# Down projection reworked so that every two weight steps share one PSUM accumulation, with four down-weight buffers

A Trainium2 kernel in raw Bass, reviewed for correctness before it was run.

## The reference

~~~python
import math
import jax, jax.numpy as jnp
from jax import lax
import numpy as np
D_MODEL = 1024
BATCH = 1
SEQ = 1024
DEPTH = 1
DEC_BATCH = 8
DEC_SEQ = 16
PAST_LEN = 256
CHUNK = 64
RET_HEADS = 8
RET_DK = 64
RET_DV = 64
ATT_HEADS = 8
ATT_KV_HEADS = 2
ATT_HD = 64
IDX_HEADS = 8
IDX_DIM = 64
TOPK_MAX = 256
N_BUCKETS = 32
MAX_DISTANCE = 128
D_FF = 4 * D_MODEL
Q_BLOCK = 128
ROPE_BASE = 10000.0
EPS = 1e-6
RET_W = RET_HEADS * RET_DV
ATT_W = ATT_HEADS * ATT_HD
MIX_W = RET_W + ATT_W
SPLIT_SIZES = [RET_HEADS * RET_DK, RET_HEADS * RET_DK, RET_W, RET_W,
               ATT_W, ATT_KV_HEADS * ATT_HD, ATT_KV_HEADS * ATT_HD,
               IDX_HEADS * IDX_DIM, IDX_DIM, IDX_HEADS]
D_IN = sum(SPLIT_SIZES)
SPLIT_OFFSETS = [int(o) for o in np.cumsum(SPLIT_SIZES)[:-1]]
kernel_name = "hybrid_retention_dsa_stream_step"
def rms_norm(x, gain):
    xf = x.astype(jnp.float32)
    y = xf * lax.rsqrt(jnp.mean(xf * xf, axis=-1, keepdims=True) + EPS)
    return (y * gain.astype(jnp.float32)).astype(x.dtype)
def head_norm(x):
    xf = x.astype(jnp.float32)
    return xf * lax.rsqrt(jnp.mean(xf * xf, axis=-1, keepdims=True) + EPS)
def rotary(x, pos):
    half = x.shape[-1] // 2
    inv = ROPE_BASE ** (-jnp.arange(half, dtype=jnp.float32) / half)
    ang = pos.astype(jnp.float32)[:, None] * inv[None, :]
    cos = jnp.cos(ang)[:, None, :]
    sin = jnp.sin(ang)[:, None, :]
    x1, x2 = x[..., :half], x[..., half:]
    return jnp.concatenate([x1 * cos - x2 * sin, x2 * cos + x1 * sin], axis=-1).astype(x.dtype)
def retention_log_decay():
    h = jnp.arange(RET_HEADS, dtype=jnp.float32)
    return jnp.log(1.0 - jnp.exp2(-5.0 - h))
def retention_chunks(q, k, v, s0):
    C = q.shape[2]
    log_g = retention_log_decay()
    pos = jnp.arange(C, dtype=jnp.float32)
    dist = jnp.abs(pos[:, None] - pos[None, :])
    d_intra = jnp.exp(log_g[:, None, None] * dist)
    scores = jnp.einsum('bnihd,bnjhd->bnhij', q, k) * d_intra
    o = jnp.einsum('bnhij,bnjhe->bnihe', scores, v)
    k_dec = jnp.exp(log_g[None, :] * (C - 1 - pos)[:, None])
    u = jnp.einsum('bnjhd,bnjhe->nbhde', k * k_dec[..., None], v).astype(jnp.float32)
    g_chunk = jnp.exp(log_g * C)[None, :, None, None]
    def step(r, u_n):
        return g_chunk * r + u_n, r
    s_final, r_before = lax.scan(step, s0.astype(jnp.float32), u)
    q_dec = jnp.exp(log_g[None, :] * (pos + 1.0)[:, None])
    o = o + jnp.einsum('bnihd,nbhde->bnihe', q * q_dec[..., None], r_before)
    return o, s_final
def retention_mixer(q, k, v, g, pos, s0, chunk):
    B, T = q.shape[0], q.shape[1]
    nc = T // chunk
    q = rotary(q, pos)
    k = rotary(k, pos) * (RET_DK ** -0.5)
    o, s_new = retention_chunks(q.reshape(B, nc, chunk, RET_HEADS, RET_DK),
                                k.reshape(B, nc, chunk, RET_HEADS, RET_DK),
                                v.reshape(B, nc, chunk, RET_HEADS, RET_DV), s0)
    o = head_norm(o.reshape(B, T, RET_HEADS, RET_DV))
    o = (jax.nn.silu(g.astype(jnp.float32)) * o).astype(v.dtype)
    return o.reshape(B, T, RET_W), s_new
def t5_bucket(rel):
    half = N_BUCKETS // 2
    max_exact = half // 2
    ret = jnp.where(rel > 0, half, 0)
    n = jnp.abs(rel)
    nf = jnp.maximum(n, 1).astype(jnp.float32)
    large = max_exact + (jnp.log(nf / max_exact) / math.log(MAX_DISTANCE / max_exact)
                         * (half - max_exact)).astype(jnp.int32)
    large = jnp.minimum(large, half - 1)
    return ret + jnp.where(n < max_exact, n, large)
def sparse_attend(q, qi, w, q_pos, k, v, ki, rel_bias, n_sel):
    B, Tq, H, HD = q.shape
    L, KV = k.shape[1], k.shape[2]
    R = H // KV
    k_pos = jnp.arange(L, dtype=jnp.int32)
    idx = jax.nn.relu(jnp.einsum('bqhd,bsd->bqhs', qi, ki).astype(jnp.float32) * (IDX_DIM ** -0.5))
    score = jnp.einsum('bqhs,bqh->bqs', idx, w.astype(jnp.float32) * (IDX_HEADS ** -0.5))
    admissible = (k_pos[None, :] // CHUNK) <= (q_pos[:, None] // CHUNK)
    score = jnp.where(admissible[None], score, -jnp.inf)
    sel_score, sel = lax.top_k(score, n_sel)
    valid = jnp.isfinite(sel_score)
    gather = jax.vmap(lambda a, i: a[i])
    k_sel = gather(k, sel)
    v_sel = gather(v, sel)
    qg = q.reshape(B, Tq, KV, R, HD)
    logits = jnp.einsum('bqgrd,bqkgd->bqgrk', qg, k_sel).astype(jnp.float32) * (HD ** -0.5)
    rel = sel - q_pos[None, :, None]
    bias = rel_bias.astype(jnp.float32)[t5_bucket(rel)]
    bias = bias.reshape(B, Tq, n_sel, KV, R).transpose(0, 1, 3, 4, 2)
    logits = jnp.where(valid[:, :, None, None, :], logits + bias, -jnp.inf)
    p = jax.nn.softmax(logits, axis=-1)
    out = jnp.einsum('bqgrk,bqkgd->bqgrd', p.astype(v.dtype), v_sel)
    return out.reshape(B, Tq, H * HD)
def hybrid_layer(x, ret_s0, past_k, past_v, past_ki, w_in, w_out, w_up, w_down,
                 g_pre_mix, g_post_mix, g_pre_ffn, g_post_ffn, rel_bias):
    B, T, _ = x.shape
    P = past_k.shape[1]
    pos = P + jnp.arange(T, dtype=jnp.int32)
    a = rms_norm(x, g_pre_mix)
    proj = a @ w_in
    rq, rk, rv, rg, aq, ak, av, iq, ik, iw = jnp.split(proj, SPLIT_OFFSETS, axis=-1)
    chunk = min(CHUNK, T)
    o_ret, s_new = retention_mixer(rq.reshape(B, T, RET_HEADS, RET_DK), rk.reshape(B, T, RET_HEADS, RET_DK),
                                   rv.reshape(B, T, RET_HEADS, RET_DV), rg.reshape(B, T, RET_HEADS, RET_DV),
                                   pos, ret_s0, chunk)
    ak = ak.reshape(B, T, ATT_KV_HEADS, ATT_HD)
    av = av.reshape(B, T, ATT_KV_HEADS, ATT_HD)
    k_all = jnp.concatenate([past_k.astype(ak.dtype), ak], axis=1)
    v_all = jnp.concatenate([past_v.astype(av.dtype), av], axis=1)
    ki_all = jnp.concatenate([past_ki.astype(ik.dtype), ik], axis=1)
    L = k_all.shape[1]
    n_sel = min(TOPK_MAX, L // 4)
    aq = aq.reshape(B, T, ATT_HEADS, ATT_HD)
    iq = iq.reshape(B, T, IDX_HEADS, IDX_DIM)
    if T > Q_BLOCK and T % Q_BLOCK == 0:
        nb = T // Q_BLOCK
        blk = lambda t: jnp.moveaxis(t.reshape((B, nb, Q_BLOCK) + t.shape[2:]), 1, 0)
        pos_b = pos.reshape(nb, Q_BLOCK)
        o_att = lax.map(lambda args: sparse_attend(args[0], args[1], args[2], args[3],
                                                   k_all, v_all, ki_all, rel_bias, n_sel),
                        (blk(aq), blk(iq), blk(iw), pos_b))
        o_att = jnp.moveaxis(o_att, 0, 1).reshape(B, T, ATT_W)
    else:
        o_att = sparse_attend(aq, iq, iw, pos, k_all, v_all, ki_all, rel_bias, n_sel)
    mix = jnp.concatenate([o_ret.astype(x.dtype), o_att.astype(x.dtype)], axis=-1) @ w_out
    h = x + rms_norm(mix, g_post_mix)
    f = rms_norm(h, g_pre_ffn) @ w_up
    f = jnp.square(jax.nn.relu(f)) @ w_down
    y = h + rms_norm(f, g_post_ffn)
    return y, s_new, ak, av, ik
def setup_inputs(seed: int = 0) -> dict:
    key = jax.random.key(seed)
    ks = jax.random.split(key, 16)
    nrm = lambda k, shape, s: jax.random.normal(k, shape, jnp.float32) * s
    return {
        "x_prompt": nrm(ks[0], (BATCH, SEQ, D_MODEL), 1.0),
        "x_sample": nrm(ks[1], (DEC_BATCH, DEC_SEQ, D_MODEL), 1.0),
        "state_ret": nrm(ks[2], (DEPTH, DEC_BATCH, RET_HEADS, RET_DK, RET_DV), 1.0),
        "cache_k": nrm(ks[3], (DEPTH, DEC_BATCH, PAST_LEN, ATT_KV_HEADS, ATT_HD), 1.0),
        "cache_v": nrm(ks[4], (DEPTH, DEC_BATCH, PAST_LEN, ATT_KV_HEADS, ATT_HD), 1.0),
        "cache_kidx": nrm(ks[5], (DEPTH, DEC_BATCH, PAST_LEN, IDX_DIM), 1.0),
        "w_in": nrm(ks[6], (DEPTH, D_MODEL, D_IN), D_MODEL ** -0.5),
        "w_out": nrm(ks[7], (DEPTH, MIX_W, D_MODEL), MIX_W ** -0.5),
        "w_up": nrm(ks[8], (DEPTH, D_MODEL, D_FF), D_MODEL ** -0.5),
        "w_down": nrm(ks[9], (DEPTH, D_FF, D_MODEL), D_FF ** -0.5),
        "g_pre_mix": 1.0 + nrm(ks[10], (DEPTH, D_MODEL), 0.05),
        "g_post_mix": 1.0 + nrm(ks[11], (DEPTH, D_MODEL), 0.05),
        "g_pre_ffn": 1.0 + nrm(ks[12], (DEPTH, D_MODEL), 0.05),
        "g_post_ffn": 1.0 + nrm(ks[13], (DEPTH, D_MODEL), 0.05),
        "rel_bias": nrm(ks[14], (N_BUCKETS, ATT_HEADS), 0.5),
    }
def reference(x_prompt, x_sample, state_ret, cache_k, cache_v, cache_kidx,
              w_in, w_out, w_up, w_down, g_pre_mix, g_post_mix, g_pre_ffn, g_post_ffn, rel_bias):
    Bp = x_prompt.shape[0]
    empty_kv = jnp.zeros((Bp, 0, ATT_KV_HEADS, ATT_HD), x_prompt.dtype)
    empty_ki = jnp.zeros((Bp, 0, IDX_DIM), x_prompt.dtype)
    zero_state = jnp.zeros((Bp, RET_HEADS, RET_DK, RET_DV), jnp.float32)
    yp, ys = x_prompt, x_sample
    sp_l, kp_l, vp_l, ip_l = [], [], [], []
    ss_l, ks_l, vs_l, is_l = [], [], [], []
    for l in range(DEPTH):
        lw = (w_in[l], w_out[l], w_up[l], w_down[l], g_pre_mix[l], g_post_mix[l],
              g_pre_ffn[l], g_post_ffn[l], rel_bias)
        yp, sp, kp, vp, ip = hybrid_layer(yp, zero_state, empty_kv, empty_kv, empty_ki, *lw)
        ys, ss, k_s, v_s, i_s = hybrid_layer(ys, state_ret[l], cache_k[l], cache_v[l], cache_kidx[l], *lw)
        sp_l.append(sp); kp_l.append(kp); vp_l.append(vp); ip_l.append(ip)
        ss_l.append(ss); ks_l.append(k_s); vs_l.append(v_s); is_l.append(i_s)
    return (yp, ys,
            jnp.stack(sp_l), jnp.stack(kp_l), jnp.stack(vp_l), jnp.stack(ip_l),
            jnp.stack(ss_l), jnp.stack(ks_l), jnp.stack(vs_l), jnp.stack(is_l))
_drawn_inputs = setup_inputs
def setup_inputs(seed=0):
    import zlib
    import numpy as np
    out = dict(_drawn_inputs(seed))
    spreads = {}
    factors = {}
    for name, (base, spread) in spreads.items():
        noise = np.random.default_rng([zlib.crc32(name.encode()), seed]).standard_normal(out[name].shape)
        drawn = base * np.exp(spread * noise) if base else spread * noise
        out[name] = __import__('jax').numpy.asarray(drawn.astype(out[name].dtype))
    for name, factor in factors.items():
        out[name] = (out[name] * factor).astype(out[name].dtype)
    return out
~~~

## The kernel before

This version passed the check below.

Parts that the change does not touch are left out, as marked.

~~~python
from collections import namedtuple
from contextlib import ExitStack
import concourse.bass as bass
from concourse import mybir
from concourse.alu_op_type import AluOpType as ALU
import numpy as np
ACT = mybir.ActivationFunctionType
AX = mybir.AxisListType
F32 = mybir.dt.float32
F32R = mybir.dt.float32r
I32 = mybir.dt.int32
F16 = mybir.dt.float16
BF16 = mybir.dt.bfloat16
P = 128
D = 1024
DC = D // P
SEQ, STREAMS, NEW, PAST = 1024, 8, 16, 256
PT = SEQ // P
TILES = PT + 1
TOK = TILES * P
HEADS, HD = 8, 64
PAIRS = HEADS // 2
KV = 2
CHUNK = 64
TOPK, TOPK_S = 256, (PAST + NEW) // 4
LS = PAST + NEW
BUCKETS, MAX_DIST = 32, 128
DFF = 4 * D
EPS = 1e-6
O_RQ, O_AQ, O_AK, O_IQ, O_IK, D_IN = 0, 2048, 2560, 2816, 3328, 3400
FB = 256
FC = FB // P
STEPS = DFF // FB
GT = 384
GROUPS = TOK // GT
KH = DC // 2
HT = SEQ // 2
OUTSIDE = float(np.float32(-3.0e38))
MASKED = 1.0e30
HIGHEST = 3.0e38
TOEP = 400
Z_COLS = 392
SELECTED = [2, 3, 4, PT, 5, 6, 7]
MASK_ORDER = [3, 0, 1, 2, 4, 5, 6]
BY_DVE = 4
Q_ORDER = [PT] + list(range(PT))
BIT_STEPS, RANK_STEPS = 32, 11
RANK_FROM = 34
CLASS_ORDER = [4, 5, 6, 0, 1, 2, 3]
def constants():
# ... lines 51 to 55 left out
    pos = np.concatenate([np.arange(SEQ), PAST + np.tile(np.arange(NEW), STREAMS)]).astype(f)
# ... lines 57 to 113 left out
def hybrid_layer_kernel(nc, a, o):
# ... lines 115 to 126 left out
    mix = nc.dram_tensor("mix_scratch", [TOK, D], F32, kind="Internal").ap()
    hres = nc.dram_tensor("h_scratch", [TOK, D], F32, kind="Internal").ap()
    f_d = nc.dram_tensor("f_scratch", [STEPS, P, FC, TOK], F32, kind="Internal").ap()
    aq_d = nc.dram_tensor("aq_scratch", [TOK, 4 * P], F32, kind="Internal").ap()
    iw_d = nc.dram_tensor("iw_scratch", [P, HEADS], F32, kind="Internal").ap()
    toep_d = nc.dram_tensor("toeplitz_scratch", [HEADS, NEW, TOEP + 1], F32, kind="Internal").ap()
    with ExitStack() as top:
        sems, sem_scope = {}, [top.enter_context(ExitStack())]
        def sem(name):
            if name not in sems:
                sems[name] = sem_scope[-1].enter_context(nc.semaphore(name))
            return sems[name]
        def alloc(ctx, name, shape, dt=F32):
            return ctx.enter_context(nc.sbuf_tensor(name, shape, dt))
# ... lines 141 to 163 left out
        with ExitStack() as banks:
            bank = lambda name, n: banks.enter_context(nc.psum_tensor(name, [P, n], F32))
# ... lines 166 to 232 left out
RING = 12
STREAM_START, STREAM_GAP = 2, 6
class WeightRing:
    def __init__(self, nc, ctx, sem, w_in, stage, spare):
# ... lines 237 to 260 left out
        self.hi = ctx.enter_context(nc.sbuf_tensor("w_hi", [P, RING, 512], F32R))
        self.lo = ctx.enter_context(nc.sbuf_tensor("w_lo", [P, RING, 512], F32R))
# ... lines 263 to 312 left out
def three_products(nc, out, lhs, rhs, first, last, onto=False):
    nc.tensor.matmul(out, lhs[0], rhs[0], start=first, stop=False, skip_group_check=onto)
    nc.tensor.matmul(out, lhs[0], rhs[1], start=False, stop=False, skip_group_check=onto)
    return nc.tensor.matmul(out, lhs[1], rhs[0], start=False, stop=last, skip_group_check=onto)
def split_points(first, units):
    plan = {u: [] for u in range(units)}
    for c in range(4):
# ... lines 320 to 322 left out
def index_block(nc, a, x_p, x_s, rows, sem, ident, a_tile, ring, akT, x, score, iw_d, toep_d, caches):
    ck_pf, cv_pf, ci_pf, ck_sf, cv_sf, ci_sf = caches
    QT = list(range(2, PT)) + [PT]
    NQ = len(QT)
# ... lines 327 to 329 left out
    NU = len(units)
# ... lines 331 to 336 left out
    with ExitStack() as ctx:
        sb = lambda n, s, dt=F32: ctx.enter_context(nc.sbuf_tensor(n, s, dt))
        with ExitStack() as early:
            eb = lambda n, s, dt=F32: early.enter_context(nc.sbuf_tensor(n, s, dt))
# ... lines 341 to 355 left out
        pj = [ctx.enter_context(nc.psum_tensor(f"ix_pj{i}", [P, 512], F32)) for i in range(2)]
        tq = [ctx.enter_context(nc.psum_tensor(f"ix_tq{i}", [P, 512], F32)) for i in range(2)]
        ix = [ctx.enter_context(nc.psum_tensor(f"ix_ps{i}", [P, 512], F32)) for i in range(3)]
        sm = ctx.enter_context(nc.psum_tensor("ix_sum", [P, 512], F32))
# ... lines 360 to 427 left out
        def _(act):
# ... lines 429 to 507 left out
            for n in range(NQ + 1):
                for c in range(DC):
# ... lines 510 to 513 left out
                    for j in group(n, c):
                        w = units[j][3]
                        act.wait_ge(scored, j + 1)
                        if j >= 3:
                            act.wait_ge(added, j - 2)
                        nc.scalar.activation(rl[:, j % 3, 0:w], ix[j % 3][:, 0:w], ACT.Relu,
                                             scale=float(HD ** -0.5)).then_inc(relued, 1)
# ... lines 521 to 565 left out
        def _(dve):
# ... lines 567 to 578 left out
            def rows_lo(t):
                for k in range(2):
                    dve.wait_ge(hi_done, 2 * t + k + 1)
                    chunks = slice(4 * k, 4 * k + 4)
                    nc.vector.tensor_tensor(a_tile(1, t)[:, chunks],
                                            xbank[2 * (t % 2) + k][:].rearrange("p (c n) -> p c n", c=4),
                                            a_tile(0, t)[:, chunks].bitcast(F32), ALU.subtract).then_inc(lo_done, 1)
            def keys_lo(t):
                dve.wait_ge(z_kept, t + 1)
                k = slice(t * P, (t + 1) * P)
                nc.vector.tensor_tensor(ikT[1][:, k], tq[t % 2][:, P:2 * P], ikT[0][:, k].bitcast(F32),
                                        ALU.subtract).then_inc(z_kept_lo, 1)
            dve.wait_ge(norm_in, 32)
            scale(0)
# ... lines 593 to 606 left out
            def low(n):
                dve.wait_ge(q_hi, n + 1)
                nc.vector.tensor_tensor(qs[:, n % 2, :, 1],
                                        pj[(TILES + n) % 2][:].rearrange("p (h d) -> p h d", h=HEADS),
                                        qs[:, n % 2, :, 0].bitcast(F32), ALU.subtract).then_inc(q_lo, 1)
            def past_low(s):
                dve.wait_ge(p_kept, s + 1)
                nc.vector.tensor_tensor(kiT[1][:, s % 2, 0:PAST], tq[s % 2][:, 0:PAST],
                                        kiT[0][:, s % 2, 0:PAST].bitcast(F32), ALU.subtract).then_inc(p_kept_lo, 1)
            for n in range(NQ + 1):
                for c in range(DC):
                    if n == NQ and c >= DC - 2:
                        past_low(c - DC + 2)
                    for j in group(n, c):
# ... lines 621 to 623 left out
                        if h == 0:
                            nc.vector.tensor_scalar(acc, r, iw[:, t, h:h + 1], None, ALU.mult).then_inc(added, 1)
                        else:
                            dve.wait_ge(added, j)
                            nc.vector.scalar_tensor_tensor(acc, r, iw[:, t, h:h + 1], acc,
                                                           ALU.mult, ALU.add).then_inc(added, 1)
                if group(n, DC - 1):
                    t = QT[n - 2]
                    dve.wait_ge(added, group(n, DC - 1)[-1] + 1)
                    nc.vector.memset(score[t][0:CHUNK, P * (t + 1) - CHUNK:P * (t + 1)],
                                     OUTSIDE).then_inc(s_copied, 1)
# ... lines 635 to 653 left out
        def _(pe):
# ... lines 655 to 673 left out
            for t in range(TILES):
# ... lines 675 to 679 left out
                for c in range(DC):
# ... lines 681 to 688 left out
                    if t == TILES - 1 and c < DC - 1:
                        mm.then_inc(ring.used, 1)
                mm.then_inc(proj, 1)
                if t == 0:
# ... lines 693 to 715 left out
            for n in range(NQ + 1):
# ... lines 717 to 722 left out
                for c in range(DC):
                    if n < NQ:
# ... lines 725 to 731 left out
                        elif n == NQ - 1:
                            mm.then_inc(ring.used, 1)
                    if c == 2 and n >= 1:
                        turn_queries(n - 1)
# ... lines 736 to 768 left out
def retention_programs(nc, ctx, wide, narrow, a, sem, ident, a_tile, ring, score, spare, mix, aq_d, st_p, st_s):
    NR = PAIRS * TILES
    NT = NR + TILES
    FIRST = 2
    sb = lambda n, s, dt=F32: ctx.enter_context(nc.sbuf_tensor(n, s, dt))
# ... lines 774 to 819 left out
    NA = ns - BY_DVE
# ... lines 821 to 825 left out
    def sync_first(sp):
# ... lines 827 to 838 left out
        LOADS = (0, 1, 4, 6)
# ... lines 840 to 1015 left out
    def vector(dve):
# ... lines 1017 to 1042 left out
        def settle_bit(i):
            counted(i + 1)
            nc.vector.tensor_tensor(c_diff[:].bitcast(F32), c_sum[:], goal[:, 0, :],
                                    ALU.subtract).then_inc(sl_diff, 1)
            dve.wait_ge(sl_diff, i + 1)
            dve.wait_ge(sl_set, 1 if i == 0 else 2)
# ... lines 1049 to 1097 left out
        def classify(m):
            cells = score[SELECTED[CLASS_ORDER[m]]][:]
            dve.wait_ge(sl_above, m + 1)
            dve.wait_ge(sl_side, m + 1)
            nc.vector.tensor_tensor(cells, above[m % 2][:, 0:cells.shape[1]], cells, ALU.subtract).then_inc(sl_class, 1)
        def settle_rank(i):
            counted(BIT_STEPS + i + 1)
# ... lines 1105 to 1228 left out
    def tensor(pe):
# ... lines 1230 to 1286 left out
        for i in range(NT):
# ... lines 1288 to 1290 left out
            for c in range(DC):
# ... lines 1292 to 1297 left out
                if i < NR and t == TILES - 1 and c < DC - 1:
                    mm.then_inc(ring.used, 1)
                if c == DC - 1:
                    mm.then_inc(proj, 1)
# ... lines 1302 to 1316 left out
def attention_programs(nc, ctx, wide, narrow, a, sem, ident, ring, mask_out, aq_d, akT, mask, toep_d, spare, bias_s, mix, ck_pf, cv_pf, cv_s,
                    w_out, w_mix, w_raw):
    NU = PT * HEADS
    NS = STREAMS
    KTS = [(0, P), (P, P), (2 * P, NEW)]
    sb = lambda n, s, dt=F32: ctx.enter_context(nc.sbuf_tensor(n, s, dt))
# ... lines 1323 to 1344 left out
    with ExitStack() as streams_only:
        fold = streams_only.enter_context(nc.sbuf_tensor("fold", [P, STREAMS, P], F32R))
        mask_s = streams_only.enter_context(nc.sbuf_tensor("mask_s", [P, LS], F32R))
        vnew = streams_only.enter_context(nc.sbuf_tensor("vnew", [NEW, STREAMS, P], F32))
# ... lines 1349 to 1471 left out
    def scalar(act):
# ... lines 1473 to 1505 left out
        def exps(u):
# ... lines 1507 to 1510 left out
            L = P * (t + 1)
# ... lines 1512 to 1538 left out
    def vector(dve):
        def logits_s(s):
# ... lines 1541 to 1545 left out
            nc.vector.tensor_tensor_reduce(ps[:, s % 2], bank_of("logits", s)[:, 0:LS], bias_s[:], 0.125, HIGHEST,
                                           ALU.add, ALU.min, mns[:, s:s + 1]).then_inc(s_lg, 1)
        def invert_s(s):
            dve.wait_ge(s_exp, s + 1)
# ... lines 1550 to 1558 left out
        def logits(u):
            nonlocal far
            t, h = head(u)
            L = P * (t + 1)
# ... lines 1563 to 1596 left out
        def lower_queries(n):
            for p in pieces_of(n):
# ... lines 1599 to 1603 left out
                if pieces_of(n).index(p) < 2:
                    high = out
                nc.vector.tensor_tensor(out, src, high.bitcast(F32), ALU.subtract).then_inc(q_lo, 1)
        for u in range(NU + 3):
            for n in queries_at(u):
# ... lines 1609 to 1624 left out
    def gpsimd(pool):
        for t in range(PT):
# ... lines 1627 to 1639 left out
            for c in range(2 * (t - 3), 2 * (t - 2)) if 3 <= t < PT - 1 else ():
                pool.wait_ge(w_hi, c + 1)
                nc.gpsimd.tensor_tensor(w_mix[1][:, c], w_raw[:, c % 2], w_mix[0][:, c].bitcast(F32),
                                        ALU.subtract).then_inc(w_lo, 1)
    def tensor(pe):
        readers = dict(keys=k_kept, logits=s_lg, probs=p_kept, turned=s_kept, out=s_o)
# ... lines 1646 to 1703 left out
        def qk_u(u):
# ... lines 1705 to 1707 left out
            L = P * (t + 1)
# ... lines 1709 to 1760 left out
SLOTS = 10
A21, A22, S1, S2, S4, S3 = 4, 5, 6, 7, 8, 9
SPLITS = 8
FIRST_ORDER, ORDER = [0, 1, 2, 3, 6, 7, 4, 5], list(range(SPLITS))
# ... lines 1765 to 1768 left out
class Room:
    def __init__(self, nc, stage, under):
# ... lines 1771 to 1778 left out
        self.xo = both("xo", 49152, [P, DC, P])
        self.x_sum = at("x_sum", 57344, [P, 4, KH, HT])
        self.raw_u = at("raw_u", 90112, [P, DC, FB])
        self.wu = both("wu", 98304, [P, SLOTS, KH, P])
        self.w_sum = at("w_sum", 139264, [P, 4, KH, P])
        hi, lo = 98304, 98304 + 20480
        slot = 2048
        self.h = at("ob_h", hi + 2 * slot, [P, 2, D])
        self.x = at("ob_x", lo + 2 * slot, [P, 2, D])
        self.mT = [at("ob_mT_hi", hi + S1 * slot, [P, DC, P], F32R), at("ob_mT_lo", lo + S1 * slot, [P, DC, P], F32R)]
        self.g1, self.junk = at("ob_g1", hi + S4 * slot, [P, D]), at("ob_junk", lo + S4 * slot, [P, D])
        self.g2, self.st = at("ob_g2", 147456, [P, D]), at("ob_st", 151552, [P, 6, TILES])
        self.fn_st = at("fn_st", 151808, [P, 3, TILES])
        flat = [u[:].rearrange("p c t -> p (c t)") for u in under]
        self.x_comb = [v.rearrange("p (j c n) -> p j c n", j=4, c=KH) for v in flat]
        self.wd = [[v[:, k * FB * DC:(k + 1) * FB * DC].rearrange("p (f n) -> p f n", f=FC) for k in range(2)] for v in flat]
        self.f_out = [at(f"f_out{i}", 57344 + 9216 * i, [P, FC, TOK]) for i in range(2)]
        self.f_raw = [at("f_raw0", 57344 + 18432, [P, FC, TOK]), at("f_raw1", 57344, [P, FC, TOK])]
        self.dump = at("dump", 57344 + 27648, [P, D])
        self.acc = at("acc", 98304, [P, TILES, D])
        flat = [u[:].rearrange("p j c n -> p (j c n)") for u in self.xb]
        self.fT = [v[:, 0:2 * FC * GT].rearrange("p (b f n) -> p b f n", b=2, f=FC) for v in flat]
        flat = stage[:].rearrange("p b d -> p (b d)")
        self.kept = [flat[:, 512 * i:512 * (i + 1)] for i in range(3)]
        self.fo = flat[:, 1536:1792]
def up_columns(w_up, first):
    return w_up.rearrange("(c p) n -> p c n", p=P)[:, :, first:first + FB]
def down_rows(w_down, first):
    return w_down[first:first + FB, :].rearrange("(c p) n -> p c n", p=P)
class UpWeights:
    def __init__(self, nc, sem, room):
# ... lines 1810 to 1816 left out
    def load(self, sp, w_up, n):
        if n >= 1:
            sp.wait_ge(self.lo_done, SPLITS * n)
            sp.wait_ge(self.sum_done, 4 * n)
        sp.dma_start(self.room.raw_u[:], up_columns(w_up, n * FB)).then_inc(self.landed, 16)
    def add(self, dve, n, k):
        if k == 0:
# ... lines 1824 to 1832 left out
    def split_hi(self, act, n, i):
# ... lines 1834 to 1838 left out
        if before >= 0:
            act.wait_ge(self.used, SPLITS * before + {0: 7, 1: 7, 2: 3, 3: 4, 4: 5, 5: 6, 6: 7, 7: 8}[i])
        self.nc.scalar.activation(self.room.wu[0][:, weight_slot(n, i)], self.source(i), ACT.Copy).then_inc(self.hi_done, 1)
    def split_lo(self, pool, n, i):
        pool.wait_ge(self.hi_done, split_count(n, i))
        s = weight_slot(n, i)
        self.nc.gpsimd.tensor_tensor(self.room.wu[1][:, s], self.source(i), self.room.wu[0][:, s].bitcast(F32),
                                     ALU.subtract).then_inc(self.lo_done, 1)
def output_programs(nc, wide, narrow, a, x_p, x_s, rows, w_up, sem, ident, mix, hres, room, half):
    w, mx, mT, x, h, g1, g2, junk, st = (room.under, room.stage, room.mT, room.x, room.h, room.g1, room.g2, room.junk,
# ... lines 1849 to 1861 left out
    HALF = PT // 2
# ... lines 1863 to 1893 left out
    def rows_lo(dve, t):
        if not HALF <= t < PT:
            for k in range(2):
# ... lines 1897 to 1899 left out
                nc.vector.tensor_tensor(target(1, t, k), bank(k), target(0, t, k).bitcast(F32),
                                        ALU.subtract).then_inc(n_lo, 1)
            return
        first, second, third = (xc[:, j, :, cols(t)] for j in range(3))
        dve.wait_ge(h_turned, 2 * t + 1)
        dve.wait_ge(n_raw, 2 * (t - HALF) + 1)
        nc.vector.tensor_tensor(first, bank(0), first, ALU.subtract).then_inc(n_lo, 1)
        dve.wait_ge(n_raw, his(t) + 1)
        nc.vector.tensor_tensor(third, bank(0), third, ALU.subtract).then_inc(n_lo, 1)
        dve.wait_ge(n_lo, los(t) + 1)
        nc.vector.tensor_tensor(second, bank(1), first, ALU.subtract).then_inc(n_lo, 1)
        dve.wait_ge(n_hi, his(t) + 1)
        nc.vector.tensor_tensor(target(1, t, 1), bank(1), target(0, t, 1).bitcast(F32),
                                ALU.subtract).then_inc(n_lo, 1)
    def last_sum(pool, t):
        pool.wait_ge(n_lo, los(t) + 3)
        pool.wait_ge(n_raw, 2 * (t - HALF) + 2)
        second, fourth = (xc[:, j, :, cols(t)] for j in (1, 3))
        nc.gpsimd.tensor_tensor(fourth, fourth, second, ALU.subtract).then_inc(n_last, 1)
    def sums_hi(act, j):
        act.wait_ge(y_done, TILES)
# ... lines 1921 to 1925 left out
    def sums_lo(dve, j):
        dve.wait_ge(c_hi, j + 1)
        nc.vector.tensor_tensor(room.x_comb[1][:, j], xc[:, j], room.x_comb[0][:, j].bitcast(F32),
                                ALU.subtract).then_inc(c_lo, 1)
    def turn(src, first_bank, done):
        for c in range(DC):
# ... lines 1932 to 1935 left out
    def turn_h(pe, t):
        pe.wait_ge(hn_done, t + 1)
        if t >= 1:
            pe.wait_ge(n_lo, los(t))
            pe.wait_ge(n_raw, his(min(t, PT)))
        turn(x[:, t % 2], 2, h_turned)
    def scalar(act):
# ... lines 1943 to 2006 left out
    def vector(dve):
        def mix_lo(t):
            for k in range(2):
                dve.wait_ge(m_hi, 2 * t + k + 1)
                nc.vector.tensor_tensor(mT[1][:, 4 * k:4 * k + 4], tb[k].rearrange("p (c n) -> p c n", c=4),
                                        mT[0][:, 4 * k:4 * k + 4].bitcast(F32), ALU.subtract).then_inc(m_lo, 1)
        def normalize(t):
            dve.wait_ge(rs_done, 2 * t + 1)
# ... lines 2015 to 2066 left out
def up_programs(nc, wide, paired, w_up, sem, ident, room, f_d):
# ... lines 2068 to 2082 left out
    LOS = 4 * PT - PT + 2
# ... lines 2084 to 2099 left out
    def scalar(act):
# ... lines 2101 to 2106 left out
        def step(n):
            act.wait_ge(used, SPLITS * n + 1)
            if n >= 1:
                act.wait_ge(formed, x11(n))
            nc.scalar.activation(kept[0], first[n % 2], ACT.Copy).then_inc(keep_done, 1)
            if n == 0:
                split(0, 5)
                room.sums_hi(act, 2)
            act.wait_ge(used, SPLITS * n + 3)
            if n >= 1:
                act.wait_ge(formed, x22(n))
            nc.scalar.activation(kept[1], side, ACT.Copy).then_inc(keep_done, 1)
            if n >= 1:
                keep_odd(n - 1)
            act.wait_ge(used, SPLITS * n + 4)
            if n >= 1:
                act.wait_ge(formed, x12(n))
            nc.scalar.activation(kept[2], first[n % 2], ACT.Copy).then_inc(keep_done, 1)
            if n == 0:
                room.rows_hi(act, PT)
# ... lines 2127 to 2129 left out
            if n + 1 < STEPS:
                for i in range(6):
                    split(n + 1, i)
            act.wait_ge(used, SPLITS * n + 7)
            if n >= 1:
                act.wait_ge(fo_turned, n)
            nc.scalar.activation(fo, odd, ACT.Relu).then_inc(fo_read, 1)
            act.wait_ge(fo_read, n + 1)
            nc.scalar.activation(fo, fo, ACT.Square).then_inc(fo_done, 1)
            act.wait_ge(used, SPLITS * n + 8)
            room_free(act, n)
            cells = f_out[n % 2][:, 1, 0:HT]
            nc.scalar.activation(cells, first[n % 2], ACT.Relu).then_inc(x21, 1)
            act.wait_ge(x21, n + 1)
            nc.scalar.activation(cells, cells, ACT.Square).then_inc(f21, 1)
            if n + 1 < STEPS:
                split(n + 1, 6)
                split(n + 1, 7)
        def keep_odd(n):
            act.wait_ge(fo_turned, n + 1)
            nc.scalar.activation(f_out[n % 2][:, :, SEQ:TOK], turned.rearrange("p (f n) -> p f n", f=FC),
                                 ACT.Copy).then_inc(fo_kept, 1)
            store(act, n)
        for n in range(STEPS):
# ... lines 2154 to 2169 left out
    def vector(dve):
        def squared(cells, count):
            dve.wait_ge(formed, count)
            nc.vector.scalar_tensor_tensor(cells, cells, 0.0, cells, ALU.max, ALU.mult).then_inc(squared_done, 1)
        def step(n):
            out = f_out[n % 2]
            dve.wait_ge(used, SPLITS * n + 2)
            dve.wait_ge(keep_done, keep1(n + 1))
            room_free(dve, n)
            cells = out[:, 0, 0:HT]
            nc.vector.tensor_tensor(cells, cross, kept[0], ALU.add).then_inc(formed, 1)
            squared(cells, x11(n + 1))
            if n == 0:
                room.sums_lo(dve, 2)
                room.rows_lo(dve, PT)
            elif n + 1 < STEPS:
                add_weights(n + 1)
            dve.wait_ge(used, SPLITS * n + 5)
            dve.wait_ge(keep_done, keep2(n + 1))
            cells = out[:, 0, HT:SEQ]
            nc.vector.tensor_tensor(cells, side, kept[2], ALU.add).then_inc(formed, 1)
            squared(cells, x12(n + 1))
            if n == 0:
                room.sums_lo(dve, 3)
            dve.wait_ge(used, SPLITS * n + 6)
            dve.wait_ge(keep_done, keep5(n + 1))
            cells = out[:, 1, HT:SEQ]
            nc.vector.tensor_tensor(cells, first[n % 2], kept[1], ALU.add).then_inc(formed, 1)
            squared(cells, x22(n + 1))
            if n == 0:
# ... lines 2200 to 2206 left out
    def tensor(pe):
        def product(slot, moving, out, opening):
            for c in range(KH):
                mm = three_products(nc, out, [v[:, slot, c] for v in wu], [v[:, c] for v in moving],
                                    opening and c == 0, c == KH - 1, not opening)
            mm.then_inc(used, 1)
        def odd_tile(n):
            if n >= 1:
# ... lines 2215 to 2220 left out
            for c in range(DC):
                k = a11 + c // KH
                mm = three_products(nc, odd.rearrange("p (f n) -> p f n", f=FC), [v[:, c] for v in xo],
                                    [v[:, k:A21 + c // KH + 1:A21 - a11, c % KH] for v in wu], c == 0, c == DC - 1)
            mm.then_inc(used, 1)
        def turn_odd(n):
            pe.wait_ge(fo_done, n + 1)
            if n >= 1:
                pe.wait_ge(fo_kept, n)
            for f in range(FC):
                mm = nc.tensor.transpose(turned[:, f * P:(f + 1) * P], fo[:, f * P:(f + 1) * P], ident[:])
# ... lines 2232 to 2235 left out
        for n in range(STEPS):
            a = first[n % 2]
            pe.wait_ge(u_lo, split_count(n, 1))
            if n >= 2:
                pe.wait_ge(x21, n - 1)
            product(weight_slot(n, 0), b(0), a, True)
            if n >= 1:
                pe.wait_ge(formed, x11(n))
            product(weight_slot(n, 1), b(1), cross, True)
            if n >= 1:
                turn_odd(n - 1)
                pe.wait_ge(formed, x12(n))
            else:
                pe.wait_ge(c_lo, 1)
# ... lines 2250 to 2260 left out
            product(S4, b(2), side, False)
            pe.wait_ge(keep_done, keep2(n + 1))
            pe.wait_ge(u_lo, split_count(n, 5))
            if n == 0:
                pe.wait_ge(c_lo, 3)
            product(S3, t(2), a, False)
            odd_tile(n)
            pe.wait_ge(formed, x22(n + 1))
            if n == 0:
                pe.wait_ge(c_lo, 4)
            product(A22, t(3), a, False)
        turn_odd(STEPS - 1)
    return Programs(sync_first, sync, scalar, gpsimd, vector, tensor)
def down_programs(nc, wide, paired, a, rows, w_down, sem, room, half, f_d, hres, y_p, y_s):
    Q = STEPS * GROUPS
    PAIR = STEPS - 2
    order = [(n, g) for n in range(PAIR) for g in range(GROUPS)] + [(n, g) for g in range(GROUPS) for n in (PAIR, PAIR + 1)]
    place = {ng: q for q, ng in enumerate(order)}
    OVER = SPLITS * (STEPS - 1)
    raw_d, raw_f, fT, wd, acc = room.raw_u, room.f_raw, room.fT, room.wd, room.acc
    dn = [paired[0], wide[1], wide[0], paired[1]]
    raw_d = room.raw_u[:].rearrange("p c n -> p (c n)").rearrange("p (f n) -> p f n", f=FC)
    used, u_lo, u_sum, c_lo = sem("ml_product"), sem("ml_u_lo"), sem("ml_u_sum"), sem("ml_c_lo")
    formed, x21, fo_kept = sem("ml_formed"), sem("ml_x21"), sem("ml_fo_kept")
    f_stored = [sem("ml_f_stored0"), sem("ml_f_stored1")]
    d_in, d_hi, d_lo = sem("ml_d_in"), sem("ml_d_hi"), sem("ml_d_lo")
    f_in, f_hi, f_lo = [sem("ml_f_in0"), sem("ml_f_in1")], sem("ml_f_hi"), sem("ml_f_lo")
    dn_done, added = sem("ml_dn"), sem("ml_added")
    h_out = [sem("ob_h_out0"), sem("ob_h_out1")]
    flat = room.raw_u[:].rearrange("p c n -> p (c n)")
    gain, junk = (flat[:, i * D:(i + 1) * D] for i in range(2))
    hb = [room.stage[:, 0], room.stage[:, 1], junk]
    squares, st = room.dump, room.fn_st
    gain_in, h_in, H_IN = sem("ob_gain_in"), [sem(f"ob_{n}") for n in ("x_in0", "x_in1", "m_in0")], (80, 64, 80)
    sq_done, ms_done, rs_done = (sem(f"ob_{n}") for n in ("sq", "ms", "rs"))
    NORMS = 2 * TILES
    n_done, y_done = sem("fn_n"), sem("fn_y")
    y_out, z_done = sem("fn_y_out"), sem("fn_z")
    ADDED = TILES * PAIR
    def weights_in(sp, n):
        if n == 0:
            sp.wait_ge(u_lo, SPLITS * STEPS)
            sp.wait_ge(u_sum, 4 * STEPS)
        else:
            sp.wait_ge(d_lo, n)
        sp.dma_start(raw_d, down_rows(w_down, n * FB)).then_inc(d_in, 16)
    def rows_in(sp, n):
        if n == 0:
            sp.wait_ge(c_lo, 4)
        elif n == 1:
            sp.wait_ge(f_stored[0], 16 * (STEPS // 2))
        else:
            sp.wait_ge(f_lo, GROUPS * (n - 1))
        sp.wait_ge(f_stored[n % 2], 16 * (n // 2 + 1))
        sp.dma_start(raw_f[n % 2][:], f_d[n]).then_inc(f_in[n % 2], 16)
    def sync_first(sp):
        rows_in(sp, 0)
        weights_in(sp, 0)
        rows_in(sp, 1)
    def sync(sp):
        for n in range(1, STEPS):
            weights_in(sp, n)
            if n + 1 < STEPS:
                rows_in(sp, n + 1)
        def finished(t):
            sp.wait_ge(*((y_done, t + 1) if t < 7 else (z_done, t - 6)))
        def residual_in(t):
            if t >= 3:
                finished(t - 3)
            sp.dma_start(hb[t % 3], hres[t * P:(t + 1) * P]).then_inc(h_in[t % 3], 16)
        sp.wait_ge(h_out[0], 16 * 5)
        sp.wait_ge(h_out[1], 16 * 4)
        sp.wait_ge(d_lo, STEPS)
        sp.dma_start(gain, broadcast_row(a["g_post_ffn"])).then_inc(gain_in, 16)
        for t in range(3):
            residual_in(t)
        for t in range(TILES):
            finished(t)
            if t + 3 < TILES:
                residual_in(t + 3)
            sp.dma_start(rows(y_p, y_s, t), acc[:, t]).then_inc(y_out, 16)
        sp.wait_ge(y_out, 16 * TILES)
    def weights_hi(act, n):
        act.wait_ge(d_in, 16 * (n + 1))
        if n < 2:
            act.wait_ge(used, OVER + 3 + n)
        else:
            act.wait_ge(dn_done, TILES * (n - 1))
        nc.scalar.activation(wd[0][n % 2], raw_d, ACT.Copy).then_inc(d_hi, 1)
    def rows_hi(act, q):
        n, g = order[q]
        act.wait_ge(f_in[n % 2], 16 * (n // 2 + 1))
        if q < 2:
            act.wait_ge(used, OVER + 1)
        else:
            act.wait_ge(dn_done, 3 * (q - 1))
        nc.scalar.activation(fT[0][:, q % 2], raw_f[n % 2][:, :, g * GT:(g + 1) * GT], ACT.Copy).then_inc(f_hi, 1)
    def rows_lo(dve, q):
        n, g = order[q]
        dve.wait_ge(f_hi, q + 1)
        nc.vector.tensor_tensor(fT[1][:, q % 2], raw_f[n % 2][:, :, g * GT:(g + 1) * GT],
                                fT[0][:, q % 2].bitcast(F32), ALU.subtract).then_inc(f_lo, 1)
    def down_hi(act):
        weights_hi(act, 0)
        rows_hi(act, 0)
    def down_lo(dve):
        rows_lo(dve, 0)
    def scalar(act):
        def sums(t):
            act.wait_ge(added, ADDED + t + 1)
            if t >= 1:
                act.wait_ge(sq_done, NORMS + t)
            nc.scalar.activation(squares[:], acc[:, t], ACT.Square, accum_out=st[:, 0, t:t + 1]).then_inc(sq_done, 1)
        for q in range(Q):
            n, g = order[q]
            if n == PAIR and g == 0:
                weights_hi(act, n + 1)
            if q + 1 < Q:
                rows_hi(act, q + 1)
            if g == 0 and n < PAIR:
                weights_hi(act, n + 1)
            if n == PAIR + 1:
                for t in range(3 * g, 3 * g + 3):
                    sums(t)
    def gpsimd(pool):
        for n in range(STEPS):
            pool.wait_ge(d_hi, n + 1)
            nc.gpsimd.tensor_tensor(wd[1][n % 2], raw_d, wd[0][n % 2].bitcast(F32), ALU.subtract).then_inc(d_lo, 1)
        def rescale(t):
            pool.wait_ge(sq_done, NORMS + t + 1)
            nc.gpsimd.tensor_scalar(st[:, 1, t:t + 1], st[:, 0, t:t + 1], 1.0 / D, EPS,
                                    ALU.mult, ALU.add).then_inc(ms_done, 1)
            pool.wait_ge(ms_done, NORMS + t + 1)
            nc.gpsimd.tensor_tensor(st[:, 2, t:t + 1], st[:, 1, t:t + 1], half[:], ALU.pow).then_inc(rs_done, 1)
        def residual(t):
            pool.wait_ge(n_done, t + 1)
            pool.wait_ge(h_in[t % 3], H_IN[t % 3] + 16 * (t // 3 + 1))
            nc.gpsimd.tensor_tensor(acc[:, t], acc[:, t], hb[t % 3], ALU.add).then_inc(y_done, 1)
        for g in range(2):
            for t in range(3 * g, 3 * g + 3):
                rescale(t)
            for t in range(3 * g, 3 * g + 3):
                residual(t)
        rescale(6)
        rescale(7)
        residual(6)
        rescale(8)
    def vector(dve):
        def add(n, t):
            d = TILES * min(n, PAIR) + t
            dve.wait_ge(dn_done, 3 * place[n, t // 3] + t % 3 + 1)
            if n == 0:
                nc.vector.tensor_copy(acc[:, t], dn[d % 4][:]).then_inc(added, 1)
            else:
                nc.vector.tensor_tensor(acc[:, t], dn[d % 4][:], acc[:, t], ALU.add).then_inc(added, 1)
        def normalize(t):
            if t == 0:
                dve.wait_ge(gain_in, 48)
            dve.wait_ge(rs_done, NORMS + t + 1)
            nc.vector.scalar_tensor_tensor(acc[:, t], acc[:, t], st[:, 2, t:t + 1], gain,
                                           ALU.mult, ALU.mult).then_inc(n_done, 1)
        def weigh(t):
            dve.wait_ge(sq_done, NORMS + t + 1)
            nc.vector.tensor_tensor(acc[:, t], acc[:, t], gain, ALU.mult).then_inc(n_done, 1)
        def scaled_residual(t):
            dve.wait_ge(n_done, t + 1)
            dve.wait_ge(rs_done, NORMS + t + 1)
            dve.wait_ge(h_in[t % 3], H_IN[t % 3] + 16 * (t // 3 + 1))
            nc.vector.scalar_tensor_tensor(acc[:, t], acc[:, t], st[:, 2, t:t + 1], hb[t % 3],
                                           ALU.mult, ALU.add).then_inc(z_done, 1)
        for q in range(Q - 1):
            n, g = order[q]
            rows_lo(dve, q + 1)
            if n == PAIR and g >= 1:
                for t in range(3 * g - 3, 3 * g):
                    normalize(t)
            if n != PAIR:
                for t in range(3 * g, 3 * g + 3):
                    add(n, t)
        add(PAIR + 1, 6)
        add(PAIR + 1, 7)
        normalize(6)
        add(PAIR + 1, 8)
        for t in (7, 8):
            weigh(t)
            scaled_residual(t)
    def tensor(pe):
        for q, (n, g) in enumerate(order):
            if g == 0:
                pe.wait_ge(d_lo, n + 1)
            pe.wait_ge(f_lo, q + 1)
            for j in range(3):
                d = TILES * min(n, PAIR) + 3 * g + j
                if d < 2:
                    pe.wait_ge(formed, 3 * STEPS)
                elif d == 2:
                    pe.wait_ge(fo_kept, STEPS)
                elif d == 3:
                    pe.wait_ge(x21, STEPS)
                elif n <= PAIR:
                    pe.wait_ge(added, d - 3)
                opens, closes = n <= PAIR, n != PAIR
                for m in range(2):
                    for f in range(FC):
                        mm = three_products(nc, dn[d % 4][:, m * 512:(m + 1) * 512],
                                            [v[:, q % 2, f, j * P:(j + 1) * P] for v in fT],
                                            [v[n % 2][:, f, m * 512:(m + 1) * 512] for v in wd],
                                            opens and f == 0, closes and f == FC - 1)
                mm.then_inc(dn_done, 1)
    room.down_hi, room.down_lo = down_hi, down_lo
    return Programs(sync_first, sync, scalar, gpsimd, vector, tensor)
_INS = ["x_prompt", "x_sample", "state_ret", "cache_k", "cache_v", "cache_kidx", "w_in", "w_out", "w_up",
        "w_down", "g_pre_mix", "g_post_mix", "g_pre_ffn", "g_post_ffn", "rel_bias"]
_OUTS = [(1, SEQ, D), (STREAMS, NEW, D), (1, 1, HEADS, HD, HD), (1, 1, SEQ, KV, HD), (1, 1, SEQ, KV, HD),
         (1, 1, SEQ, HD), (1, STREAMS, HEADS, HD, HD), (1, STREAMS, NEW, KV, HD), (1, STREAMS, NEW, KV, HD),
         (1, STREAMS, NEW, HD)]
def kernel(**inputs):
    import concourse.bacc as bacc
    from concourse.bass_utils import run_bass_kernel_spmd as run
    nc = bacc.Bacc("TRN2", target_bir_lowering=False, num_devices=1, dynamic_dma_scratch_size=1024)
    arrays, aps = {}, {}
    named = {n: np.ascontiguousarray(inputs[n]) for n in _INS}
    named.update(constants())
    for name, v in named.items():
        arrays[f"in_{name}"] = v
        aps[name] = nc.dram_tensor(f"in_{name}", v.shape, mybir.dt.from_np(v.dtype), kind="ExternalInput").ap()
    outs = [nc.dram_tensor(f"out_{i}", s, F32, kind="ExternalOutput").ap() for i, s in enumerate(_OUTS)]
# ... lines 2488 to 2491 left out
~~~

## The change

The down projection now takes its sixteen weight steps in pairs. For each group of three token tiles, steps `first` and `first + 1` accumulate into the same PSUM tile, so VectorE adds into `acc` once per pair instead of once per step. The weight buffers in `wd` grow from two to four over the freed `x_comb` space, so the next pair can be split while the current pair is multiplied. Waits and buffer indices are restated for the new order, the `f_lo` wait in `rows_in` through `place`.

~~~diff
--- before.py
+++ after.py
@@ -1790,9 +1790,9 @@
         self.g2, self.st = at("ob_g2", 147456, [P, D]), at("ob_st", 151552, [P, 6, TILES])
         self.fn_st = at("fn_st", 151808, [P, 3, TILES])
         flat = [u[:].rearrange("p c t -> p (c t)") for u in under]
         self.x_comb = [v.rearrange("p (j c n) -> p j c n", j=4, c=KH) for v in flat]
-        self.wd = [[v[:, k * FB * DC:(k + 1) * FB * DC].rearrange("p (f n) -> p f n", f=FC) for k in range(2)] for v in flat]
+        self.wd = [[v[:, k * FB * DC:(k + 1) * FB * DC].rearrange("p (f n) -> p f n", f=FC) for k in range(4)] for v in flat]
         self.f_out = [at(f"f_out{i}", 57344 + 9216 * i, [P, FC, TOK]) for i in range(2)]
         self.f_raw = [at("f_raw0", 57344 + 18432, [P, FC, TOK]), at("f_raw1", 57344, [P, FC, TOK])]
         self.dump = at("dump", 57344 + 27648, [P, D])
         self.acc = at("acc", 98304, [P, TILES, D])
@@ -2272,10 +2272,9 @@
         turn_odd(STEPS - 1)
     return Programs(sync_first, sync, scalar, gpsimd, vector, tensor)
 def down_programs(nc, wide, paired, a, rows, w_down, sem, room, half, f_d, hres, y_p, y_s):
     Q = STEPS * GROUPS
-    PAIR = STEPS - 2
-    order = [(n, g) for n in range(PAIR) for g in range(GROUPS)] + [(n, g) for g in range(GROUPS) for n in (PAIR, PAIR + 1)]
+    order = [(n, g) for first in range(0, STEPS, 2) for g in range(GROUPS) for n in (first, first + 1)]
     place = {ng: q for q, ng in enumerate(order)}
     OVER = SPLITS * (STEPS - 1)
     raw_d, raw_f, fT, wd, acc = room.raw_u, room.f_raw, room.fT, room.wd, room.acc
     dn = [paired[0], wide[1], wide[0], paired[1]]
@@ -2295,9 +2294,9 @@
     sq_done, ms_done, rs_done = (sem(f"ob_{n}") for n in ("sq", "ms", "rs"))
     NORMS = 2 * TILES
     n_done, y_done = sem("fn_n"), sem("fn_y")
     y_out, z_done = sem("fn_y_out"), sem("fn_z")
-    ADDED = TILES * PAIR
+    ADDED = TILES * (STEPS // 2 - 1)
     def weights_in(sp, n):
         if n == 0:
             sp.wait_ge(u_lo, SPLITS * STEPS)
             sp.wait_ge(u_sum, 4 * STEPS)
@@ -2309,9 +2308,9 @@
             sp.wait_ge(c_lo, 4)
         elif n == 1:
             sp.wait_ge(f_stored[0], 16 * (STEPS // 2))
         else:
-            sp.wait_ge(f_lo, GROUPS * (n - 1))
+            sp.wait_ge(f_lo, place[n - 2, GROUPS - 1] + 1)
         sp.wait_ge(f_stored[n % 2], 16 * (n // 2 + 1))
         sp.dma_start(raw_f[n % 2][:], f_d[n]).then_inc(f_in[n % 2], 16)
     def sync_first(sp):
         rows_in(sp, 0)
@@ -2341,13 +2340,13 @@
             sp.dma_start(rows(y_p, y_s, t), acc[:, t]).then_inc(y_out, 16)
         sp.wait_ge(y_out, 16 * TILES)
     def weights_hi(act, n):
         act.wait_ge(d_in, 16 * (n + 1))
-        if n < 2:
-            act.wait_ge(used, OVER + 3 + n)
+        if n < 4:
+            act.wait_ge(used, OVER + (3, 4, 6, 8)[n])
         else:
-            act.wait_ge(dn_done, TILES * (n - 1))
-        nc.scalar.activation(wd[0][n % 2], raw_d, ACT.Copy).then_inc(d_hi, 1)
+            act.wait_ge(dn_done, 2 * TILES * (n // 2 - 1))
+        nc.scalar.activation(wd[0][n % 4], raw_d, ACT.Copy).then_inc(d_hi, 1)
     def rows_hi(act, q):
         n, g = order[q]
         act.wait_ge(f_in[n % 2], 16 * (n // 2 + 1))
         if q < 2:
@@ -2372,21 +2371,21 @@
                 act.wait_ge(sq_done, NORMS + t)
             nc.scalar.activation(squares[:], acc[:, t], ACT.Square, accum_out=st[:, 0, t:t + 1]).then_inc(sq_done, 1)
         for q in range(Q):
             n, g = order[q]
-            if n == PAIR and g == 0:
-                weights_hi(act, n + 1)
+            if q == 0:
+                weights_hi(act, 1)
             if q + 1 < Q:
                 rows_hi(act, q + 1)
-            if g == 0 and n < PAIR:
-                weights_hi(act, n + 1)
-            if n == PAIR + 1:
+            if n % 2 == 0 and 1 <= g and n + 2 < STEPS:
+                weights_hi(act, n + g + 1)
+            if n == STEPS - 1:
                 for t in range(3 * g, 3 * g + 3):
                     sums(t)
     def gpsimd(pool):
         for n in range(STEPS):
             pool.wait_ge(d_hi, n + 1)
-            nc.gpsimd.tensor_tensor(wd[1][n % 2], raw_d, wd[0][n % 2].bitcast(F32), ALU.subtract).then_inc(d_lo, 1)
+            nc.gpsimd.tensor_tensor(wd[1][n % 4], raw_d, wd[0][n % 4].bitcast(F32), ALU.subtract).then_inc(d_lo, 1)
         def rescale(t):
             pool.wait_ge(sq_done, NORMS + t + 1)
             nc.gpsimd.tensor_scalar(st[:, 1, t:t + 1], st[:, 0, t:t + 1], 1.0 / D, EPS,
                                     ALU.mult, ALU.add).then_inc(ms_done, 1)
@@ -2406,11 +2405,11 @@
         residual(6)
         rescale(8)
     def vector(dve):
         def add(n, t):
-            d = TILES * min(n, PAIR) + t
+            d = TILES * (n // 2) + t
             dve.wait_ge(dn_done, 3 * place[n, t // 3] + t % 3 + 1)
-            if n == 0:
+            if n == 1:
                 nc.vector.tensor_copy(acc[:, t], dn[d % 4][:]).then_inc(added, 1)
             else:
                 nc.vector.tensor_tensor(acc[:, t], dn[d % 4][:], acc[:, t], ALU.add).then_inc(added, 1)
         def normalize(t):
@@ -2430,18 +2429,18 @@
                                            ALU.mult, ALU.add).then_inc(z_done, 1)
         for q in range(Q - 1):
             n, g = order[q]
             rows_lo(dve, q + 1)
-            if n == PAIR and g >= 1:
+            if n == STEPS - 2 and g >= 1:
                 for t in range(3 * g - 3, 3 * g):
                     normalize(t)
-            if n != PAIR:
+            if n % 2 == 1:
                 for t in range(3 * g, 3 * g + 3):
                     add(n, t)
-        add(PAIR + 1, 6)
-        add(PAIR + 1, 7)
+        add(STEPS - 1, 6)
+        add(STEPS - 1, 7)
         normalize(6)
-        add(PAIR + 1, 8)
+        add(STEPS - 1, 8)
         for t in (7, 8):
             weigh(t)
             scaled_residual(t)
     def tensor(pe):
@@ -2449,23 +2448,24 @@
             if g == 0:
                 pe.wait_ge(d_lo, n + 1)
             pe.wait_ge(f_lo, q + 1)
             for j in range(3):
-                d = TILES * min(n, PAIR) + 3 * g + j
-                if d < 2:
-                    pe.wait_ge(formed, 3 * STEPS)
-                elif d == 2:
-                    pe.wait_ge(fo_kept, STEPS)
-                elif d == 3:
-                    pe.wait_ge(x21, STEPS)
-                elif n <= PAIR:
-                    pe.wait_ge(added, d - 3)
-                opens, closes = n <= PAIR, n != PAIR
+                d = TILES * (n // 2) + 3 * g + j
+                opens, closes = n % 2 == 0, n % 2 == 1
+                if opens:
+                    if d < 2:
+                        pe.wait_ge(formed, 3 * STEPS)
+                    elif d == 2:
+                        pe.wait_ge(fo_kept, STEPS)
+                    elif d == 3:
+                        pe.wait_ge(x21, STEPS)
+                    else:
+                        pe.wait_ge(added, d - 3)
                 for m in range(2):
                     for f in range(FC):
                         mm = three_products(nc, dn[d % 4][:, m * 512:(m + 1) * 512],
                                             [v[:, q % 2, f, j * P:(j + 1) * P] for v in fT],
-                                            [v[n % 2][:, f, m * 512:(m + 1) * 512] for v in wd],
+                                            [v[n % 4][:, f, m * 512:(m + 1) * 512] for v in wd],
                                             opens and f == 0, closes and f == FC - 1)
                 mm.then_inc(dn_done, 1)
     room.down_hi, room.down_lo = down_hi, down_lo
     return Programs(sync_first, sync, scalar, gpsimd, vector, tensor)
~~~

## The check

The check is the build for the chip, then a run in the instruction-level simulator with its race detector on. The run must end, and the outputs must be finite and agree with the reference within bounds. The ways it can end:

A. it passes
B. a data race: two accesses to the same memory (SBUF, PSUM or DRAM) that nothing orders, a PSUM bank conflict among them
C. a semaphore race: a wait that different increments can meet, or an increment or clear that is not ordered with a wait and can change what the wait sees
D. deadlock or hang: instructions wait on each other for ever, whether the build finds the cycle, the simulator stops, or the run times out
E. NaN or inf turns up in an output or on the way
F. wrong values: finite, but they differ from the reference by more than the check allows
G. a read of memory that was never written or still holds another tile's data, or an access out of bounds
H. the build refuses the kernel: no space, an operand or instruction that the hardware rules do not allow, or a check of the builder such as low-precision accumulation
I. the chip stops the program with an error

## The review, before the run

With STEPS = 16 and GROUPS = 3, `order` begins q0=(0,0), q1=(1,0), q2=(0,1), q3=(1,1), q4=(0,2), q5=(1,2), and Q is 48.

**Load order against split order (least trust).** SP is one in-order program and its loop is unchanged: `weights_in(sp, n)` and then `rows_in(sp, n + 1)`, for n from 1.
- At n=1 it issues weights 1, then enters `rows_in(2)`. That waits `f_lo >= place[0, 2] + 1`, which is 5. Only after it does SP reach `weights_in(2)`.
- `f_lo` = 5 is the increment of `rows_lo(4)`. It waits `f_hi >= 5`, which is `rows_hi(4)` on ScalarE.
- ScalarE runs `weights_hi(1)` and `rows_hi(1)` at q=0, then `rows_hi(2)` at q=1. At q=2 it runs `rows_hi(3)` and then `weights_hi(2)`, because n=0 and g=1 meet `n % 2 == 0 and 1 <= g`. `rows_hi(4)` comes only at q=3.
- `weights_hi(2)` begins with `act.wait_ge(d_in, 16 * (n + 1))`, which is 48. `d_in` then stands at 32, and the third increment is `weights_in(2)`.

The cycle is closed: ScalarE waits for weights 2, and SP holds weights 2 behind rows 2. Rows 2 waits for `rows_lo(4)`, which waits for `rows_hi(4)`, which sits behind ScalarE's wait. `d_in` is incremented only in `weights_in`, and `f_lo` only in `rows_lo`, so nothing else can meet these waits. VectorE stops in `rows_lo(4)` with `f_hi` at 4, and TensorE stops at q=4 waiting for `f_lo >= 5`. Pool waits for `d_hi >= 3`.

The old order avoided this. Rows 2 waited for `GROUPS * 1` = 3 splits, all of step 0, and `weights_hi(2)` came at q=3, after `rows_hi(4)`. In the new order step 0's last group is q=4, so the raw row buffer is freed later while the weight split comes earlier.

**`wd` over `x_comb`.** Each `wd` buffer is 256 × 8 = 2048 columns, exactly one `x_comb` block of 4 × 512, so four fill 8192. In the up step the blocks t(2) and t(3) are read by products 6 and 8, with the odd tile at 7. The waits `(3, 4, 6, 8)` are consistent with that. Products 3 and 4 are partly out of sight, but their waits are the old ones. Safe.

**Reuse of `wd`.** Weight 4 or 5 waits `dn_done >= 18`, which is all six q of the first pair. Pool writes the low half behind `d_hi`, so it inherits that wait. Safe.

**`raw_d` and `raw_f`.** Raw weights are replaced after `d_lo >= n`. Raw rows are replaced after the last `rows_lo` of step n-2, which is after its `rows_hi`. The data order is right; only progress fails.

**`fT`.** `rows_hi(q)` waits `dn_done >= 3 * (q - 1)`, so TensorE has finished q-2. Safe.

**PSUM.** `d = 9 * (n // 2) + 3 * g + j` is the same for both steps of a pair, and the odd step neither opens nor waits. An opening step waits `added >= d - 3`, which is the evacuation of d-4 in the same tile. VectorE adds in d order, three per odd q. The three open groups lie in separate banks, so no start flag clears another's bits. Safe.

**`acc` and the ending.** The first add is now n == 1 and uses `tensor_copy`, so nothing unwritten is read. There are 72 adds, and `ADDED` = 63 fits `sums`, which runs in the last odd step. `normalize` for the earlier group falls at n == 14 with g >= 1, after those adds. Safe.

**Numerics and build.** The split and the three products are unchanged, and two steps summed in PSUM are harmless. No new shape or operand kind appears.

Up to q=2 no access looks unordered, so the stall should be the first failure.

Chances: A 2%, B 2%, C 1%, D 92%, E 0.5%, F 1%, G 0.5%, H 0.5%, I 0.5%.
Forecast: D

## The result

The version deadlocked.

~~~text
DeadlockException: Deadlock detected!
simulate(): machine quiescent with 29 timeline(s) still parked — deadlock:
  core 0 I-16187: parked on SemWait { wait: SyncWait { sync_type: semaphore, id: 118, ant_name: Some("ml_f_lo"), wait_mode: sem_ge_imm, wait_value: Some(5), wait_reg: None }, receive_overhead_ns: 12 }
  core 0 I-2749: parked on SemWait { wait: SyncWait { sync_type: semaphore, id: 118, ant_name: Some("ml_f_lo"), wait_mode: sem_ge_imm, wait_value: Some(5), wait_reg: None }, receive_overhead_ns: 0 }
  core 0 I-5594: parked on SemWait { wait: SyncWait { sync_type: semaphore, id: 124, ant_name: Some("ml_d_in"), wait_mode: sem_ge_imm, wait_value: Some(48), wait_reg: None }, receive_overhead_ns: 4 }
  core 0 I-6865: parked on SemWait { wait: SyncWait { sync_type: semaphore, id: 123, ant_name: Some("ml_d_hi"), wait_mode: sem_ge_imm, wait_value: Some(3), wait_reg: None }, receive_overhead_ns: 35 }
  core 0 I-6867: parked on DeviceAcquire { device: Engine { engine: Pool, component: WAIT_STAGE }, role: OTHER, parts: DeviceParts { mask: 65535, mode: 0 } }
  core 0 I-6869: parked on DeviceAcquire { device: Engine { engine: Pool, component: WAIT_STAGE }, role: OTHER, parts: DeviceParts { mask: 65535, mode: 0 } }
  core 0 I-6871: parked on DeviceAcquire { device: Engine { engine: Pool, component: WAIT_STAGE }, role: OTHER, parts: DeviceParts { mask: 65535, mode: 0 } }
  core 0 I-6873: parked on DeviceAcquire { device: Engine { engine: Pool, component: WAIT_STAGE }, role: OTHER, parts: DeviceParts { mask: 65535, mode: 0 } }
  core 0 I-6875: parked on DeviceAcquire { device: Engine { engine: Pool, component: WAIT_STAGE }, role: OTHER, parts: DeviceParts { mask: 65535, mode: 0 } }
  core 0 I-6877: parked on DeviceAcquire { device: Engine { engine: Pool, component: WAIT_STAGE }, role: OTHER, parts: DeviceParts { mask: 65535, mode: 0 } }
  core 0 I-6879: parked on DeviceAcquire { device: Engine { engine: Pool, component: WAIT_STAGE }, role: OTHER, parts: DeviceParts { mask: 65535, mode: 0 } }
  core 0 I-6881: parked on DeviceAcquire { device: Engine { engine: Pool, component: WAIT_STAGE }, role: OTHER, parts: DeviceParts { mask: 65535, mode: 0 } }
  core 0 I-6889: parked on DeviceAcquire { device: Engine { engine: Pool, component: ISSUE_QUEUE }, role: OTHER, parts: DeviceParts { mask: 65535, mode: 0 } }
  core 0 I-9800: parked on SemWait { wait: SyncWait { sync_type: semaphore, id: 119, ant_name: Some("ml_f_hi"), wait_mode: sem_ge_imm, wait_value: Some(5), wait_reg: None }, receive_overhead
~~~

## The repair

A later version passed the same check. Against the failing version:

~~~diff
--- before.py
+++ after.py
@@ -2311,22 +2311,22 @@
         else:
             sp.wait_ge(f_lo, place[n - 2, GROUPS - 1] + 1)
         sp.wait_ge(f_stored[n % 2], 16 * (n // 2 + 1))
         sp.dma_start(raw_f[n % 2][:], f_d[n]).then_inc(f_in[n % 2], 16)
     def sync_first(sp):
         rows_in(sp, 0)
         weights_in(sp, 0)
         rows_in(sp, 1)
     def sync(sp):
-        for n in range(1, STEPS):
+        weights_in(sp, 1)
+        for n in range(2, STEPS):
             weights_in(sp, n)
-            if n + 1 < STEPS:
-                rows_in(sp, n + 1)
+            rows_in(sp, n)
         def finished(t):
             sp.wait_ge(*((y_done, t + 1) if t < 7 else (z_done, t - 6)))
         def residual_in(t):
             if t >= 3:
                 finished(t - 3)
             sp.dma_start(hb[t % 3], hres[t * P:(t + 1) * P]).then_inc(h_in[t % 3], 16)
         sp.wait_ge(h_out[0], 16 * 5)
         sp.wait_ge(h_out[1], 16 * 4)
         sp.wait_ge(d_lo, STEPS)
~~~

## Why

**The fault.** Two programs take the same resources in opposite orders, and the new group order closes a cycle between them, through VectorE. The SP loop was left unchanged. For n = 1 it issues `weights_in(1)` and then `rows_in(2)`, so `weights_in(2)` comes only afterwards.

In the new `order`, step 0 no longer occupies q = 0, 1, 2. It occupies q = 0, 2 and 4, so `place[0, 2]` is 4. The wait `sp.wait_ge(f_lo, place[n - 2, GROUPS - 1] + 1)` in `rows_in(2)` is therefore `f_lo >= 5`. That value is right as data protection, because `raw_f[0]` is still read by `rows_hi(4)` and `rows_lo(4)`.

**Code order of each party.**
- SP: `rows_in(2)`, then `weights_in(2)`.
- ScalarE at q = 2, which is (0, 1): `rows_hi(3)`, then `weights_hi(2)`, since `n % 2 == 0 and 1 <= g` holds and `n + g + 1` is 2. `rows_hi(4)` follows at q = 3.
- VectorE at loop q = 3: `rows_lo(4)`, which waits `f_hi >= 5`.

**The cycle.** `weights_hi(2)` waits `d_in >= 48`. Only `weights_in(0)` and `weights_in(1)` have been issued, so `d_in` is 32. The third load stands behind SP's `f_lo >= 5`. The fifth `f_lo` increment comes from `rows_lo(4)`, which needs the fifth `f_hi` increment from `rows_hi(4)`. That instruction stands behind `weights_hi(2)` on ScalarE.

**The tool's message.**
- `ml_d_in` at 48 is ScalarE.
- `ml_f_hi` at 5 is VectorE.
- `ml_f_lo` at 5 appears twice. In the code, SP's `rows_in(2)` and TensorE at q = 4 both wait for that value.
- `ml_d_hi` at 3 is GpSimd waiting for `weights_hi(2)`. The Pool entries after it are parked on the engine's wait stage and issue queue, not on another semaphore.

**Why the earlier version ran.** There `rows_in(2)` waited for `GROUPS * 1` = 3 splits, supplied by q = 0 to 2. `weights_hi(2)` came at q = 3, after `rows_hi(4)`. The change moved the release of the row buffer later and the weight split earlier, and SP's order no longer fitted.

**The repair.** Only `sync` changes. It issues `weights_in(1)`, and then for n from 2 `weights_in(n)` before `rows_in(n)`. The same loads are issued and no wait is altered. `weights_in(2)` now waits only `d_lo >= 2`, which follows from `weights_hi(1)` at q = 0. `weights_hi(2)` then completes, ScalarE reaches `rows_hi(4)`, and `rows_in(2)` is released.

Later pairs fit too. `weights_in(4)` stands behind `rows_in(3)`, which needs `f_lo >= 6`. `rows_in(4)` needs `f_lo >= 11`, from `rows_hi(10)` at q = 9. `weights_hi(4)` is at q = 8 and no longer depends on it. In the failing order it would have, so the same conflict stood at each later even step from 4 on; the run stopped at the first. Odd steps were sound: `weights_hi(3)` at q = 4 comes after `rows_hi(5)`, which supplies the sixth `f_hi` increment that `rows_lo(5)` needs.

This cures the cycle and does not silence the check. All other lines of the change stay as they were in the version that passed: `wd` with four buffers, the PSUM sharing, `ADDED` and the `weights_hi` waits. Moving `weights_hi(2)` after `rows_hi(4)` on ScalarE would also break this cycle (not run).

The evidence does not show the rest of the 29 parked timelines, since the message is cut off.

## On a chip

Yes: the cycle lies in the kernel's own program order and semaphore counts, so a chip would stall just as the simulator did. The Trainium skill's "Debugging Trainium Hangs" lists an unsatisfiable set of semaphore waits as a cause of hangs, reported as an execute timeout. No chip run is shown.

## The review in hindsight

The review forecast D, and the result confirms it. The deciding step was to treat SP's unchanged loop as part of the change: "Only after it does SP reach `weights_in(2)`." It then put numbers on both sides, `f_lo` = 5 from `rows_lo(4)` and `d_in` = 48 at `weights_hi(2)`. It placed `weights_hi(2)` at q = 2 ahead of `rows_hi(4)` at q = 3.

Its predicted waits match the message: `f_hi >= 5` for VectorE, `f_lo >= 5` for TensorE and SP, and `d_hi >= 3` for Pool. It also said why the old order escaped, which the earlier version's pass supports.

One phrase is loose. "The three open groups lie in separate banks" counts tiles. Each 1024-column tile is accumulated as two 512-column halves, so six accumulation groups are open at once. The conclusion is unaffected, because each half fills a bank of its own.

## What to carry to other kernels

When a change reorders a compute loop, recheck the load program that feeds it, even if no line of that program changed. For each load, write down which later increment releases its wait, and whether the engine that makes that increment, or any engine it waits for in turn, must first get past a wait on a load queued behind it. A wait value restated correctly for a new order protects the data but says nothing about progress. Where two kinds of load share one in-order queue, look for each load issued ahead of one that the consuming engine needs first, and check that its wait does not depend on that engine getting past the later load.
